# A change to a kernel

A Trainium2 kernel in Tile for eight cores. Each change is traced through the code before it is run; then its result is given, and at the end why.

## The inputs

From the reference program:

~~~python
D_MODEL = 1024
BATCH = 1
SEQ = 512
DEPTH = 1
GRID_W = 64
CTX_LEN = 256
N_MIXERS = 2
RMS_EPS = 1e-6
HG_HEADS = 8
HG_KDIM = D_MODEL // HG_HEADS
HG_VDIM = D_MODEL // HG_HEADS
HG_CHUNK = 64
N_HG = (DEPTH + N_MIXERS - 1) // N_MIXERS
S5_GROUP = 16
S5_GROUPS = D_MODEL // S5_GROUP
S5_STATE = 64
S5_EIG_MAX = -1e-4
S5_DT_MIN = 1e-3
S5_DT_MAX = 1e-1
N_S5 = DEPTH // N_MIXERS
N_EXPERTS = 32
TOP_K = 4
D_FF = D_MODEL
SWIGLU_ALPHA = 1.702
SWIGLU_LIMIT = 7.0
MOE_BLOCK = 128
kernel_name = "hybrid_hgrn2_s5_moe_prefix_dit"
F32 = jnp.float32
_drawn_inputs = setup_float32
def setup_float32(seed: int = 0) -> dict:
    key = jax.random.key(0)
    keys = iter(jax.random.split(key, 40))
    def normal(shape, scale):
        return jax.random.normal(next(keys), shape, F32) * scale
    def gain(shape):
        return 1.0 + normal(shape, 0.02)
    d, g, p, gc = D_MODEL, S5_GROUPS, S5_STATE, S5_GROUP
    n_idx = jnp.arange(p, dtype=F32)
    return {
        "x": normal((BATCH, SEQ, d), 1.0),
        "c": normal((BATCH, d), 1.0),
        "ctx": normal((BATCH, CTX_LEN, d), 1.0),
        "c_ctx": normal((d,), 1.0),
        "mod_w": normal((DEPTH, d, 6 * d), d ** -0.5),
        "mod_b": normal((DEPTH, 6 * d), 0.02),
        "norm1_g": gain((DEPTH, d)),
        "norm2_g": gain((DEPTH, d)),
        "hg_w_in": normal((N_HG, d, 5 * d), d ** -0.5),
        "hg_lb_logits": normal((N_HG + 1, 2, d), 0.1),
        "hg_norm_g": gain((N_HG, d)),
        "hg_w_out": normal((N_HG, d, d), d ** -0.5),
        "s5_a_re": -0.5 + normal((N_S5, 2, g, p), 0.01),
        "s5_a_im": math.pi * n_idx + normal((N_S5, 2, g, p), 0.01),
        "s5_log_dt": jax.random.uniform(next(keys), (N_S5, 2, g), F32, math.log(S5_DT_MIN), math.log(S5_DT_MAX)),
        "s5_b_re": normal((N_S5, g, p, gc), (2 * gc) ** -0.5),
        "s5_b_im": normal((N_S5, g, p, gc), (2 * gc) ** -0.5),
        "s5_c_re": normal((N_S5, 2, g, gc, p), p ** -0.5),
        "s5_c_im": normal((N_S5, 2, g, gc, p), p ** -0.5),
        "s5_d": normal((N_S5, d), 1.0),
        "s5_w_glu": normal((N_S5, d, 2 * d), d ** -0.5),
        "s5_b_glu": normal((N_S5, 2 * d), 0.02),
        "router_w": normal((DEPTH, d, N_EXPERTS), d ** -0.5),
        "router_b": normal((DEPTH, N_EXPERTS), 0.01),
        "moe_w1": normal((DEPTH, N_EXPERTS, d, 2 * D_FF), d ** -0.5),
        "moe_b1": normal((DEPTH, N_EXPERTS, 2 * D_FF), 0.02),
        "moe_w2": normal((DEPTH, N_EXPERTS, D_FF, d), D_FF ** -0.5),
        "moe_b2": normal((DEPTH, N_EXPERTS, d), 0.02),
        "final_g": gain((d,)),
    }
def setup_float32(seed=0):
    import zlib
    import numpy as np
    out = dict(_drawn_inputs(seed))
    spreads = {}
    factors = {'ctx': 3.467,
     'hg_lb_logits': 5.943,
     'router_b': 2.955,
     'moe_b1': 6.654,
     'moe_b2': 8.0,
     'final_g': 2.726}
    for name, (base, spread) in spreads.items():
        noise = np.random.default_rng([zlib.crc32(name.encode()), seed]).standard_normal(out[name].shape)
        drawn = base * np.exp(spread * noise) if base else spread * noise
        out[name] = jnp.asarray(drawn.astype(out[name].dtype))
    for name, factor in factors.items():
        out[name] = (out[name] * factor).astype(out[name].dtype)
    return out
def setup_inputs():
    return {k: jnp.asarray(v).astype(jnp.bfloat16) for k, v in setup_float32(0).items()}
~~~

## The kernel

This version passes the check below. Parts that the changes do not touch are left out, as marked.

~~~python
from concourse import mybir
import concourse.bass as bass
BF = mybir.dt.bfloat16
F32 = mybir.dt.float32
I32 = mybir.dt.int32
ALU = mybir.AluOpType
ACT = mybir.ActivationFunctionType
AX = mybir.AxisListType
ET = mybir.EngineType
G8 = [list(range(8))]
EPS = 1e-6
def input_shard_spec():
    ab = ("core_a", "core_b")
    abh = ("core_a", "core_b", "hbm")
    return {
        "mod_w": (None, None, abh),
        "mod_b": (None, abh),
        "moe_w1": (None, ab, None, None),
        "moe_b1": (None, ab, None),
        "moe_w2": (None, ab, "hbm", None),
    }
def kernel(tc, ins, outs):
    nc = tc.nc
    V, S, P, T = nc.vector, nc.scalar, nc.gpsimd, nc.tensor
    pid = nc.partition_id()
    half = pid % 2
    ftab = nc.dram_tensor("ftab", [512, 1024], BF, kind="Internal")
    ytab = nc.dram_tensor("ytab", [640, 1024], BF, kind="Internal")
    def coll(dst, src, **kw):
        with tc.collective(replica_groups=G8, shared_outs=[dst], sems=1) as cc:
            inc = cc.remote_dma_broadcast_einops(dst, src, remote_sem=cc.sems[0], **kw)
            cc.wait_inc(cc.sems[0], inc, acquire=[dst])
    def bc(ap, shape):
        return ap.to_broadcast(shape)
    with tc.sbuf_pool(name="const", bufs=1) as cp, \
# ... lines 36 to 38 left out
        def ps(dt=F32):
            return pp.tile([128, 512 if dt == F32 else 1024], dt, name="ps", tag="ps")
        W1, W2 = {}, {}
        def alloc_expert(e, pool):
            W1[e] = pool.tile([128, 8, 2, 512], BF, name=f"w1_{e}", tag="w1")
            W2[e] = pool.tile([128, 4, 1024], BF, name=f"w2_{e}", tag="w2")
        def load_pieces(e, i0=0, i1=12):
            src = ins["moe_w1"][0, e].rearrange("(k p) (g c) -> p k g c", p=128, g=2)
            src2 = ins["moe_w2"][0, e].rearrange("(k p) n -> p k n", p=128)
            for i in range(i0, i1):
                if i < 8:
                    k, g = (i % 4) * 2, i // 4
                    nc.sync.dma_start(out=W1[e][:, k:k + 2, g, :],
                                      in_=src[:, k:k + 2, g, bass.ds(half * 512, 512)])
                else:
                    nc.sync.dma_start(out=W2[e][:, i - 8, :], in_=src2[:, i - 8, :])
        def load_expert(e, pool):
            alloc_expert(e, pool)
            load_pieces(e)
        ones_m = cp.tile([128, 128], BF, name="ones_m")
        V.memset(ones_m[:], 1.0)
        epsc = cp.tile([128, 1], F32, name="epsc")
        V.memset(epsc[:], EPS)
        ident = cp.tile([128, 128], BF, name="ident")
        P.affine_select(out=ident[:], in_=ones_m[:], pattern=[[-1, 128]], compare_op=ALU.is_equal,
                        fill=0.0, base=0, channel_multiplier=1)
        identf = cp.tile([128, 128], F32, name="identf")
        P.tensor_copy(identf[:], ident[:])
        vecb = cp.tile([128, 21], F32, name="vecb")
        n1g, n2g, hng = vecb[:, 0:8], vecb[:, 8:16], vecb[:, 16:17]
        mods = cp.tile([128, 8, 12], F32, name="mods")
        modv = mods[:].rearrange("p r (j a) -> p (r j) a", a=2)
        sh1, sc1, g1 = modv[:, 0:8], modv[:, 8:16], modv[:, 16:24, 0]
        sh2, sc2, g2 = modv[:, 24:32, 0], modv[:, 32:40, 0], modv[:, 40:48, 0]
        b2 = cp.tile([32, 1024], BF, name="b2")
        b1t = cp.tile([128, 2, 512], BF, name="b1t")
        fgr = cp.tile([128, 512], BF, name="fgr")
        tri = cp.tile([128, 128], BF, name="tri")
        iod = cp.tile([128, 256], BF, name="iod")
        sel16 = cp.tile([128, 16], BF, name="sel16")
        sele = cp.tile([128, 8, 128], BF, name="sele")
        rc = cp.tile([128, 4, 8, 5], BF, name="rc")
        basep = cp.tile([128, 1], F32, name="basep")
        negm = cp.tile([128, 1], F32, name="negm")
        pairm = cp.tile([128, 2, 64], F32, name="pairm")
        selt = cp.tile([128, 4, 64], BF, name="selt")
        htok = cp.tile([128, 512], F32, name="htok")
        g2r = cp.tile([128, 512], F32, name="g2r")
        wT = cp.tile([32, 64], BF, name="wT")
        wd = cp.tile([64, 4, 2, 8], F32, name="wd")
        wo = cp.tile([128, 4, 8], F32, name="wo")
        def col(ap, n):
            return ap.to_broadcast([128, n])
        with tc.sbuf_pool(name="front", bufs=1) as fp:
            r8 = lambda ap: ap.rearrange("(k p) -> k p", p=128)
            zt = fp.tile([128, 1024], BF, name="zt")
            V.memset(zt[:], 0.0)
            V.memset(b1t[:], 0.0)
            stga = fp.tile([22, 128], BF, name="stga")
            stgb = fp.tile([21, 128], BF, name="stgb")
            nc.scalar.dma_start(out=stga[0:8, :], in_=r8(ins["c"][0]))
            nc.scalar.dma_start(out=stga[8:16, :], in_=r8(ins["c_ctx"][:]))
            nc.scalar.dma_start(out=stga[16:22, :], in_=r8(ins["mod_b"][0]))
            modw = fp.tile([128, 8, 768], BF, name="modw", tag="modw")
            mws = ins["mod_w"][0].rearrange("(k p) n -> p k n", p=128)
            for j in range(0, 768, 256):
                nc.sync.dma_start(out=modw[:, :, j:j + 256], in_=mws[:, :, j:j + 256])
            xr = fp.tile([128, 6, 1024], BF, name="xr", tag="xr")
# ... lines 107 to 117 left out
            at = [fp.tile([128, 12], F32, name=f"at{d}") for d in range(2)]
            smask = [fp.tile([128, 12, 64], BF, name=f"smask{d}") for d in range(2)]
# ... lines 120 to 133 left out
            S.preload_act_table_set("natural_log_exp_and_others")
            def sigmoid(dst, zc, tmp):
                S.activation(tmp, zc, ACT.Exp, scale=-1.0)
                S.activation(tmp, tmp, ACT.Ln, bias=1.0)
                S.activation(dst, tmp, ACT.Exp, scale=-1.0)
            vps = ps(BF)
            T.transpose(vps[:, 0:22], stga[:], ident[0:22, 0:22])
            veca = fp.tile([128, 22], F32, name="veca")
            V.tensor_copy(veca[:], vps[:, 0:22])
            cc_ = fp.tile([128, 16], F32, name="cc_")
            V.tensor_scalar(out=cc_[:], in0=veca[:, 0:16], scalar1=-80.0, scalar2=None, op0=ALU.max)
            sg_c = fp.tile([128, 16], F32, name="sg_c")
            sigmoid(sg_c[:], cc_[:], cc_[:])
            sc_b = fp.tile([128, 4, 8], BF, name="sc_b")
            scf = sc_b[:].rearrange("p a k -> p (a k)")
            V.tensor_tensor(out=sg_c[:], in0=sg_c[:], in1=veca[:, 0:16], op=ALU.mult)
            V.tensor_copy(scf[:, 0:16], sg_c[:])
            V.tensor_tensor(out=scf[:, 16:32], in0=sg_c[:], in1=scf[:, 0:16], op=ALU.subtract)
            mps = ps()
            for j in range(6):
                for k in range(8):
                    T.matmul(mps[:, j * 4:j * 4 + 4], lhsT=modw[:, k, j * 128:(j + 1) * 128], rhs=sc_b[:, :, k],
                             start=(k == 0), stop=(k == 7))
            mod_mine = fp.tile([128, 6, 2], F32, name="mod_mine")
# ... lines 158 to 161 left out
            win = fp.tile([128, 8, 5, 128], BF, name="win")
# ... lines 163 to 167 left out
            xo = fp.tile([64, 1024], BF, name="xo")
            nc.sync.dma_start(out=xo[:], in_=ins["x"][0, bass.ds(pid * 64, 64), :])
            wout = fp.tile([128, 8, 1024], BF, name="wout")
# ... lines 171 to 173 left out
            rwb = fp.tile([128, 8, 32], BF, name="rwb")
            nc.sync.dma_start(out=rwb[:], in_=ins["router_w"][0].rearrange("(k p) e -> p k e", p=128))
            rbb = fp.tile([64, 32], BF, name="rbb")
# ... lines 177 to 189 left out
            ssq = fp.tile([128, 6], F32, name="ssq")
            rst = fp.tile([128, 6], F32, name="rst")
            xpl = [ps(BF) for _ in range(4)]
            xpc = [ps(BF) for _ in range(2)]
            for t in range(6):
# ... lines 195 to 198 left out
                if t in (1, 3):
                    junkv = fp.tile([128, 1024], BF, name="junkv")
                    V.scalar_tensor_tensor(out=junkv[:], in0=xr[:, t, :], scalar=1.0, in1=xr[:, t, :], op0=ALU.mult,
                                           op1=ALU.mult, accum_out=ssq[:, t:t + 1])
                else:
                    junk = fp.tile([128, 1024], BF, name="junk", tag="sqx")
                    S.activation(junk[:], xr[:, t, :], ACT.Square, accum_out=ssq[:, t:t + 1])
            Rb = fp.tile([128, 768], F32, name="Rb")
            Rps = [ps(), ps()]
            for i, (t0, t1) in enumerate(((0, 4), (4, 6))):
                S.activation(rst[:, t0:t1], ssq[:, t0:t1], ACT.Ln, scale=1.0 / 1024, bias=epsc[:])
                S.activation(rst[:, t0:t1], rst[:, t0:t1], ACT.Exp, scale=-0.5)
                for t in range(t0, t1):
                    T.matmul(Rps[i][:, (t - t0) * 128:(t - t0 + 1) * 128], lhsT=col(rst[:, t:t + 1], 128), rhs=identf[:],
                             start=True, stop=True)
                S.activation(Rb[:, t0 * 128:t1 * 128], Rps[i][:, 0:(t1 - t0) * 128], ACT.Copy)
            vpb = ps(BF)
            T.transpose(vpb[:, 0:21], stgb[:], ident[0:21, 0:21])
            V.tensor_copy(vecb[:], vpb[:, 0:21])
            lb0, lb1 = vecb[:, 17:19], vecb[:, 19:21]
            lbm = fp.tile([128, 2], F32, name="lbm")
            V.tensor_tensor(out=lbm[:], in0=lb0, in1=lb1, op=ALU.max)
            lbe = fp.tile([128, 2, 2], F32, name="lbe")
            V.tensor_tensor(out=lbe[:], in0=vecb[:, 17:21].rearrange("p (l d) -> p l d", d=2),
                            in1=bc(lbm[:].rearrange("p (o d) -> p o d", o=1), [128, 2, 2]), op=ALU.subtract)
            S.activation(lbe[:], lbe[:], ACT.Exp)
            lbs = fp.tile([128, 2], F32, name="lbs")
            V.tensor_tensor(out=lbs[:], in0=lbe[:, 0], in1=lbe[:, 1], op=ALU.add)
            V.reciprocal(lbs[:], lbs[:])
            omb = fp.tile([128, 2], F32, name="omb")
            V.tensor_tensor(out=omb[:], in0=lbe[:, 1], in1=lbs[:], op=ALU.mult)
            lb = fp.tile([128, 2], F32, name="lb")
            V.tensor_tensor(out=lb[:], in0=lbe[:, 0], in1=lbs[:], op=ALU.mult)
            nomb = fp.tile([128, 2], F32, name="nomb")
            V.tensor_scalar(out=nomb[:], in0=omb[:], scalar1=-1.0, scalar2=None, op0=ALU.mult)
            s1 = fp.tile([128, 8, 2], F32, name="s1")
            V.scalar_tensor_tensor(out=s1[:], in0=sc1, scalar=1.0,
                                   in1=bc(n1g.rearrange("p (k o) -> p k o", o=1), [128, 8, 2]),
                                   op0=ALU.add, op1=ALU.mult)
            shb = fp.tile([128, 8, 2, 2], BF, name="shb")
            V.tensor_copy(shb[:, :, 0, :], sh1)
            V.tensor_tensor(out=shb[:, :, 1, :], in0=sh1, in1=shb[:, :, 0, :], op=ALU.subtract)
            s2 = fp.tile([128, 8], F32, name="s2")
            xT = fp.tile([128, 8, 768], BF, name="xT")
            tmpc = fp.tile([128, 8, 256], F32, name="tmpc", tag="modw")
            for k in range(8):
                V.scalar_tensor_tensor(out=xT[:, k, 0:512], in0=xpl[k // 2][:, (k % 2) * 512:(k % 2) * 512 + 512],
                                       scalar=s1[:, k, 0:1], in1=Rb[:, 0:512], op0=ALU.mult, op1=ALU.mult)
                S.activation(tmpc[:, k, :], xpc[k // 4][:, (k % 4) * 256:(k % 4) * 256 + 256], ACT.Copy,
                             scale=s1[:, k, 1:2])
                P.tensor_tensor(out=xT[:, k, 512:768], in0=tmpc[:, k, :], in1=Rb[:, 512:768], op=ALU.mult)
            V.scalar_tensor_tensor(out=s2[:], in0=sc2, scalar=1.0, in1=n2g, op0=ALU.add, op1=ALU.mult)
            bia = fp.tile([128, 5, 2], F32, name="bia")
            def bias_of(g0, g1_):
                bps = ps()
                for g in range(g0, g1_):
                    for k in range(8):
                        T.matmul(bps[:, (g - g0) * 4:(g - g0) * 4 + 4], lhsT=win[:, k, g, :],
                                 rhs=shb[:, k].rearrange("p a b -> p (a b)"), start=(k == 0), stop=(k == 7))
                bpv = bps[:, 0:(g1_ - g0) * 4].rearrange("p (g a b) -> p g a b", a=2, b=2)
                V.tensor_copy(bia[:, g0:g1_], bpv[:, :, 0])
                V.tensor_tensor(out=bia[:, g0:g1_], in0=bia[:, g0:g1_], in1=bpv[:, :, 1], op=ALU.add)
            def proj(g, lo, hi):
                p = ps()
                for k in range(8):
                    T.matmul(p[:, 0:hi - lo], lhsT=win[:, k, g, :], rhs=xT[:, k, lo:hi], start=(k == 0), stop=(k == 7))
                return p
            def clampz(dst, p, g, a, n):
                V.tensor_scalar(out=dst, in0=p[:, 0:n], scalar1=bia[:, g, a:a + 1], scalar2=-80.0, op0=ALU.add, op1=ALU.max)
            zc = [fp.tile([128, 768], F32, name=f"zc{d}") for d in range(2)]
            zq = fp.tile([128, 512], F32, name="zq", tag="zq")
            zg = fp.tile([128, 512], F32, name="zg", tag="zt")
            sgm = [fp.tile([128, 768], F32, name=f"sgm{d}") for d in range(2)]
            lf = zc
            kk = [fp.tile([128, 768], BF, name=f"kk{d}") for d in range(2)]
            qp = [fp.tile([128, 512], BF, name=f"qp{d}") for d in range(2)]
            kp = [fp.tile([128, 768], BF, name=f"kp{d}") for d in range(2)]
            kpT = [fp.tile([128, 6, 128], BF, name=f"kpT{d}") for d in range(2)]
            Aall = [fp.tile([128, 12], F32, name=f"A{d}") for d in range(2)]
            ee = [fp.tile([128, 768], BF, name=f"ee{d}") for d in range(2)]
            eq = [fp.tile([128, 512], BF, name=f"eq{d}") for d in range(2)]
            orders = [[8, 9, 10, 11] + list(range(8)), [11, 10, 9, 8] + list(range(7, -1, -1))]
            bdl = fp.tile([128, 4, 768], F32, name="bdl", tag="xr")
            ref, lst = (31, 32), (63, 0)
            def gate_act(d):
                sigmoid(sgm[d][:], zc[d][:], zc[d][:])
                S.activation(lf[d][:], sgm[d][:], ACT.Ln, scale=omb[:, d:d + 1], bias=lb[:, d:d + 1])
                P.tensor_scalar(out=kk[d][:], in0=sgm[d][:], scalar1=nomb[:, d:d + 1], scalar2=omb[:, d:d + 1],
                                op0=ALU.mult, op1=ALU.add)
            def bview(d):
                return bdl[:, d * 2, :].rearrange("p (c t) -> p c t", t=64)
            def dview(d):
                return bdl[:, d * 2 + 1, :].rearrange("p (c t) -> p c t", t=64)
            def scan(d):
                bf_, sm = bdl[:, d * 2, :], smask[d][:].rearrange("p c t -> p (c t)")
                if d == 0:
                    V.tensor_tensor_scan(bf_, sm, lf[d][:], 0.0, ALU.mult, ALU.add)
                else:
                    V.tensor_tensor_scan(bf_[:, ::-1], sm[:, ::-1], lf[d][:, ::-1], 0.0, ALU.mult, ALU.add)
            def delta(d):
                V.tensor_tensor(out=dview(d), in0=bview(d), in1=bc(bview(d)[:, :, ref[d]:ref[d] + 1], [128, 12, 64]),
                                op=ALU.subtract)
                S.activation(ee[d][:], bdl[:, d * 2 + 1, :], ACT.Exp, scale=-1.0)
                S.activation(eq[d][:], bdl[:, d * 2 + 1, 0:512], ACT.Exp)
            def chunk_decay(d):
                def setA(dst, src, n):
                    V.tensor_tensor(out=at[d][:, dst:dst + n], in0=bview(d)[:, dst:dst + n, ref[d]],
                                    in1=dview(d)[:, src:src + n, lst[d]], op=ALU.add)
                if d == 0:
                    setA(9, 8, 3)
                    setA(0, 11, 1)
                    setA(1, 0, 7)
                else:
                    setA(8, 9, 3)
                    setA(7, 8, 1)
                    setA(0, 1, 7)
                S.activation(Aall[d][:], at[d][:], ACT.Exp)
            def kprime(d):
                V.tensor_tensor(out=kp[d][:], in0=kk[d][:], in1=ee[d][:], op=ALU.mult)
                tp = ps(BF)
                for t in range(6):
                    T.transpose(tp[:, t * 128:(t + 1) * 128], kp[d][:, t * 128:(t + 1) * 128], ident[:])
                S.activation(kpT[d][:].rearrange("p t c -> p (t c)"), tp[:, 0:768], ACT.Copy)
# ... lines 322 to 337 left out
            def silu(dst, z, nm, tag):
                e_ = fp.tile([128, 512], F32, name=nm, tag=tag)
                S.activation(e_[:], z, ACT.Exp, scale=-1.0)
                P.tensor_scalar(out=e_[:], in0=e_[:], scalar1=1.0, scalar2=1.0, op0=ALU.add, op1=ALU.mult)
                def fin_():
                    V.reciprocal(e_[:], e_[:])
                    V.tensor_tensor(out=dst, in0=z, in1=e_[:], op=ALU.mult)
                return fin_
            qs = fp.tile([128, 512], BF, name="qs")
            q_div = silu(qs[:], zq[:], "eq_", "sqx")
            vv = fp.tile([128, 6, 128], BF, name="vv")
# ... lines 349 to 359 left out
            vb = fp.tile([128, 2, 128], F32, name="vb")
# ... lines 361 to 371 left out
            ucx = [ps(), ps()]
            ul = [[ps(), ps()], None]
            def Uap(d, c):
                hh = c % 2
                if c >= 8:
                    i = d * 2 + (c - 8) // 2
                    return ucx[hh][:, i * 128:(i + 1) * 128]
                return ul[d][hh][:, (c // 2) * 128:(c // 2 + 1) * 128]
            def Umm(d):
                for c in orders[d][:-1]:
                    sl = slice((c % 2) * 64, (c % 2) * 64 + 64)
                    T.matmul(Uap(d, c), lhsT=kpT[d][sl, c // 2, :], rhs=vv[sl, c // 2, :], start=True, stop=True)
            X = [[fp.tile([128, 128], F32, name=f"X{d}{i}") for i in range(2)] for d in range(2)]
            Tst = [fp.tile([128, 8, 128], BF, name=f"T{d}", tag=("win", "xT")[d]) for d in range(2)]
            scs = fp.tile([128, 2, 4, 64], BF, name="scs")
            def step(d, i):
                c = orders[d][i]
                A = Aall[d][:, c:c + 1]
                Xi, Xo = X[d][i % 2], X[d][(i + 1) % 2]
                if c < 8:
                    if d == 0 or i % 2 == 0:
                        S.activation(Tst[d][:, c, :], Xi[:], ACT.Copy, scale=A)
                    else:
                        P.tensor_scalar(out=Tst[d][:, c, :], in0=Xi[:], scalar1=A, scalar2=None, op0=ALU.mult)
                if i == 0:
                    V.tensor_copy(Xo[:], Uap(d, c))
                elif i < 11:
                    V.scalar_tensor_tensor(out=Xo[:], in0=Xi[:], scalar=A, in1=Uap(d, c), op0=ALU.mult, op1=ALU.add)
# ... lines 400 to 405 left out
            gs = fp.tile([128, 512], F32, name="gs", tag="sgm0")
            g_div = silu(gs[:], zg[:], "eg_", "junkv")
            cmask = fp.tile([128, 2, 4, 64], BF, name="cmask")
# ... lines 409 to 415 left out
            sel = fp.tile([128, 8, 16], BF, name="sel")
# ... lines 417 to 423 left out
            for i in range(2):
                P.tensor_tensor(out=pairm[:, i, :], in0=identf[:, 0:64], in1=identf[:, 64:128], op=ALU.add)
            rwf = fp.tile([128, 8, 32], F32, name="rwf")
            P.tensor_copy(rwf[:], rwb[:])
# ... lines 428 to 447 left out
            op_ = [ps(), ps()]
            first = [True, True]
            for c in range(8):
                hh = c % 2
# ... lines 452 to 462 left out
            o_sb = fp.tile([128, 4, 2, 64], F32, name="o_sb", tag="zq")
            osq = fp.tile([128, 4, 2, 64], BF, name="osq", tag="osq")
# ... lines 465 to 472 left out
            lno = fp.tile([128, 512], F32, name="lno", tag="sqx")
            S.activation(lno[:], msp[:], ACT.Ln, scale=1.0 / 128, bias=epsc[:])
            S.activation(lno[:], lno[:], ACT.Exp, scale=-0.5)
            og = fp.tile([128, 512], BF, name="og", tag="osq")
            V.tensor_tensor(out=og[:], in0=o_sb[:].rearrange("p c h t -> p (c h t)"), in1=lno[:], op=ALU.mult)
            V.tensor_reduce(out=sel16[:], in_=sel[:].rearrange("p r u -> p u r"), axis=AX.X, op=ALU.max)
            P.memset(selt[:], 0.0)
            for t in range(4):
                P.tensor_copy(selt[:, t, :].rearrange("p (u t) -> p t u", t=4)[:, t, :], sel16[:])
            oa = fp.tile([128, 8, 64], BF, name="oa")
            coll(oa[:], og[:], rearrange="R p (S s) -> S p R s")
            hT = fp.tile([128, 8, 64], F32, name="hT", tag="xr")
            xt = ps(BF)
            for k in range(8):
                T.transpose(xt[:, k * 64:(k + 1) * 64], xo[:, k * 128:(k + 1) * 128], ident[0:64, 0:64])
            V.tensor_copy(hT[:].rearrange("p k s -> p (k s)"), xt[:, 0:512])
            s2r = fp.tile([128, 512], F32, name="s2r", tag="Rb")
            sh2r = fp.tile([128, 512], F32, name="sh2r", tag="modw")
            for src, dst in ((s2[:], s2r), (sh2, sh2r), (g2, g2r)):
                rp = ps()
                for k in range(8):
                    T.matmul(rp[(k // 4) * 64:(k // 4) * 64 + 64, (k % 4) * 128:(k % 4) * 128 + 128],
                             lhsT=col(src[:, k:k + 1], 64), rhs=identf[:], start=True, stop=True)
                S.activation(dst[:], rp[:], ACT.Copy)
            rb2 = fp.tile([64, 32], F32, name="rb2")
            rp = ps()
            for k in range(8):
                T.matmul(rp[0:64, 0:32], lhsT=col(sh2[:, k:k + 1], 64), rhs=rwf[:, k, :], start=(k == 0), stop=(k == 7))
            V.tensor_tensor(out=rb2[:], in0=rp[0:64, 0:32], in1=rbb[:], op=ALU.add)
# ... lines 502 to 504 left out
            for m in range(8):
                for h in range(8):
                    T.matmul(yp[:, m * 64:(m + 1) * 64], lhsT=wout[:, h, m * 128:(m + 1) * 128], rhs=oa[:, h, :],
                             start=(h == 0), stop=(h == 7))
            k1b = lambda ap: bc(ap.rearrange("p (k o) -> p k o", o=1), [128, 8, 64])
            yt = fp.tile([128, 8, 64], F32, name="yt", tag="zc0")
            V.tensor_tensor(out=yt[:], in0=yp[:].rearrange("p (k s) -> p k s", s=64), in1=k1b(g1), op=ALU.mult)
            V.tensor_tensor(out=hT[:], in0=hT[:], in1=yt[:], op=ALU.add)
            hsq_ = fp.tile([128, 8, 64], BF, name="hsq_", tag="sgm1")
            S.activation(hsq_[:], hT[:], ACT.Square)
            hs2 = fp.tile([128, 8, 64], F32, name="hs2", tag="zc1")
            V.tensor_tensor(out=hs2[:], in0=hT[:], in1=k1b(s2[:]), op=ALU.mult)
            rsp = ps()
            for i in range(2):
# ... lines 519 to 528 left out
            r2 = fp.tile([128, 1], F32, name="r2")
            S.activation(r2[:], rsp[:, 0:1], ACT.Ln, scale=1.0 / 1024, bias=epsc[:])
            S.activation(r2[:], r2[:], ACT.Exp, scale=-0.5)
            lg = fp.tile([64, 32], F32, name="lg")
            V.scalar_tensor_tensor(out=lg[:], in0=lp[0:64, 0:32], scalar=r2[0:64, :], in1=rb2[:], op0=ALU.mult, op1=ALU.add)
            mx = fp.tile([64, 8], F32, name="mx")
            V.max(mx[:], lg[:])
            nmx = fp.tile([64, 1], F32, name="nmx")
            V.tensor_scalar(out=nmx[:], in0=mx[:, 0:1], scalar1=-1.0, scalar2=None, op0=ALU.mult)
            ex = fp.tile([64, 32], F32, name="ex")
            S.activation(ex[:], lg[:], ACT.Exp, bias=nmx[:])
            ft = fp.tile([128, 512], F32, name="ft", tag="sgm0")
            V.scalar_tensor_tensor(out=ft[:], in0=hps[:], scalar=r2[:], in1=s2r[:], op0=ALU.mult, op1=ALU.mult)
            exm = fp.tile([64, 32], F32, name="exm")
            V.scalar_tensor_tensor(out=exm[:], in0=lg[:], scalar=mx[:, 3:4], in1=ex[:], op0=ALU.is_ge, op1=ALU.mult)
            es = fp.tile([64, 1], F32, name="es")
            V.tensor_reduce(out=es[:], in_=exm[:], axis=AX.X, op=ALU.add)
            V.reciprocal(es[:], es[:])
            V.tensor_scalar(out=wd[:], in0=bc(exm[:].rearrange("p (g o e) -> p g o e", o=1, e=8), [64, 4, 2, 8]),
                            scalar1=es[:], scalar2=None, op0=ALU.mult)
            ftok = fp.tile([128, 512], BF, name="ftok", tag="win")
            V.tensor_tensor(out=ftok[:], in0=ft[:], in1=sh2r[:], op=ALU.add)
            S.activation(htok[:], hps[:], ACT.Copy)
            S.preload_act_table_set("sigmoid_and_others")
            fv = ftab[:].rearrange("(r s) (h c) -> r h s c", r=8, h=2)
            with tc.collective(replica_groups=G8, shared_outs=[wo[:], fv], sems=2) as cc:
                i0 = cc.remote_dma_broadcast_einops(wo[:], wd[:].rearrange("p g d e -> p (g d e)"), remote_sem=cc.sems[0],
                                                    rearrange="R (u t) (S e) -> S (R u) t e", sizes=dict(t=4))
                i1 = cc.remote_dma_broadcast_einops(fv, ftok[:], remote_sem=cc.sems[1],
                                                    repeat="R (h s) c -> S R h s c", sizes=dict(h=2))
                cc.wait_inc(cc.sems[0], i0, acquire=[wo[:]])
                cc.wait_inc(cc.sems[1], i1, acquire=[fv])
            wb = fp.tile([64, 32], BF, name="wb")
            V.tensor_copy(wb[:].rearrange("p (g e) -> p g e", e=8), wd[:, :, 0, :])
            wtp = ps(BF)
            T.transpose(wtp[0:32, 0:64], wb[:], ident[0:64, 0:64])
            V.tensor_copy(wT[:], wtp[0:32, 0:64])
        with tc.sbuf_pool(name="wB", bufs=3) as wpb, tc.sbuf_pool(name="mid", bufs=1) as mp, \
                tc.sbuf_pool(name="moe", bufs=1) as xp:
            M = mp.tile([128, 4, 8], F32, name="M")
            V.tensor_scalar(out=M[:], in0=wo[:], scalar1=0.0, scalar2=None, op0=ALU.is_gt)
            pre = mp.tile([128, 5, 8], F32, name="pre")
# ... lines 571 to 573 left out
            totb = mp.tile([128, 8], BF, name="totb")
# ... lines 575 to 578 left out
            pos = mp.tile([128, 4, 8], F32, name="pos")
# ... lines 580 to 585 left out
            cnt = mp.tile([1, 8], I32, name="cnt")
            V.tensor_copy(cnt[:], cps[0:1, 8:16])
            gix, six, wsx = {}, {}, {}
            FIX = [None]
            def xt_(shape, dt, name, tag, bufs):
                d = FIX[0]
                if d is None:
                    return xp.tile(shape, dt, name=name, tag=tag, bufs=bufs)
                if name not in d:
                    d[name] = xp.tile(shape, dt, name=name, tag=tag + "x", bufs=1)
                return d[name]
            def ps_(nm, dt=F32):
                d = FIX[0]
                if d is None:
                    return ps(dt)
                if nm not in d:
                    d[nm] = ps(dt)
                return d[nm]
            def mkidx(es_, c0, nc_, tag):
                n = len(es_)
                w = 128 * nc_
                ip = ps_("hp0")
                if c0:
                    pc = xt_([128, 4, n], F32, "pc", "pc", 1)
                    V.tensor_scalar(out=pc[:], in0=pos[:, :, es_[0]:es_[0] + n], scalar1=-128.0 * c0, scalar2=None,
                                    op0=ALU.add)
                else:
                    pc = pos[:, :, es_[0]:es_[0] + n]
                for i, e in enumerate(es_):
                    Pd = xt_([128, 4, w], BF, "Pd%d" % nc_, "Pd%d" % nc_, 2)
                    for t in range(4):
                        V.tensor_scalar(out=Pd[:, t, :], in0=iod[:, 0:w],
                                                          scalar1=pc[:, t, i:i + 1], scalar2=None, op0=ALU.is_equal)
                    for c in range(nc_):
                        o = (c * n + i) * 5
                        for t in range(4):
                            T.matmul(ip[:, o:o + 5], lhsT=Pd[:, t, c * 128:c * 128 + 128], rhs=rc[:, t, e, :],
                                     start=(t == 0), stop=(t == 3))
                m = n * nc_
                iv = xt_([128, m, 5], F32, "iv", "iv" + tag, 1)
                V.tensor_copy(iv[:].rearrange("p n f -> p (n f)"), ip[:, 0:m * 5])
                t2 = xt_([128, m], F32, "t2", "t2" + tag, 1)
                V.tensor_tensor(out=t2[:], in0=iv[:, :, 0], in1=iv[:, :, 1], op=ALU.add)
                gi = xt_([128, m], I32, "gi", "gi" + tag, 1)
                V.tensor_copy(gi[:], t2[:])
                V.scalar_tensor_tensor(out=t2[:], in0=iv[:, :, 2], scalar=negm[:], in1=t2[:], op0=ALU.mult, op1=ALU.add)
                si = xt_([128, m], I32, "si", "si" + tag, 1)
                V.tensor_scalar(out=si[:], in0=t2[:], scalar1=basep[:], scalar2=None, op0=ALU.add)
                ws = xt_([128, m], F32, "ws", "ws" + tag, 1)
                V.tensor_tensor(out=ws[:], in0=iv[:, :, 3], in1=iv[:, :, 4], op=ALU.add)
                for c in range(nc_):
                    for i, e in enumerate(es_):
                        j = c * n + i
                        gix[e, c0 + c], six[e, c0 + c], wsx[e, c0 + c] = gi[:, j:j + 1], si[:, j:j + 1], ws[:, j:j + 1]
                return gi
            XG, XE, AC, AT = {}, {}, {}, {}
            gl = xp.tile([128, 512], F32, name="gl")
            sg = xp.tile([128, 512], F32, name="sg")
            li = xp.tile([128, 512], F32, name="li")
            xg_ = [xp.tile([128, 1024], BF, name=f"xg{i}") for i in range(3)]
            xe_ = [xp.tile([128, 8, 128], BF, name=f"xe{i}") for i in range(3)]
            ac_ = [xp.tile([128, 512], BF, name=f"ac{i}") for i in range(3)]
            aT_ = [xp.tile([128, 4, 128], BF, name=f"aT{i}") for i in range(3)]
            ye_ = [xp.tile([128, 1024], BF, name=f"ye{i}") for i in range(2)]
            def stG(e, c):
                xg = XG[e, c] = xg_[e % 2 if c == 0 else 2]
                P.indirect_dma_start(xg[:], None, ftab[:], bass.IndirectOffsetOnAxis(ap=gix[e, c], axis=0))
            def stT(e, c):
                xg = XG[e, c]
                tp = ps_("tp", BF)
                for k in range(8):
                    T.transpose(tp[:, k * 128:(k + 1) * 128], xg[:, k * 128:(k + 1) * 128], ident[:])
                xe = XE[e, c] = xe_[e % 2 if c == 0 else 2]
                V.tensor_copy(xe[:].rearrange("p k s -> p (k s)"), tp[:])
            def up(e, c, g):
                hp = ps_("hp%d" % g)
                T.matmul(hp[:], lhsT=sele[:, e, :], rhs=b1t[:, g, :], start=True, stop=False)
                for k in range(8):
                    T.matmul(hp[:], lhsT=XE[e, c][:, k, :], rhs=W1[e][:, k, g, :], start=False, stop=(k == 7))
                return hp
            def stA(e, c):
                hp = up(e, c, 0)
                V.tensor_scalar(out=gl[:], in0=hp[:], scalar1=7.0, scalar2=None, op0=ALU.min)
                S.activation(sg[:], gl[:], ACT.Sigmoid, scale=1.702)
                V.tensor_tensor(out=gl[:], in0=gl[:], in1=sg[:], op=ALU.mult)
                hp = up(e, c, 1)
                V.tensor_scalar(out=li[:], in0=hp[:], scalar1=7.0, scalar2=-7.0, op0=ALU.min, op1=ALU.max)
                ac = AC[e, c] = ac_[e % 2 if c == 0 else 2]
                V.scalar_tensor_tensor(out=ac[:], in0=li[:], scalar=1.0, in1=gl[:], op0=ALU.add, op1=ALU.mult)
            def stB0(e, c):
                ac = AC[e, c]
                ap_ = ps_("tp", BF)
                for j in range(4):
                    T.transpose(ap_[:, j * 128:(j + 1) * 128], ac[:, j * 128:(j + 1) * 128], ident[:])
                aT = AT[e, c] = aT_[e % 2 if c == 0 else 2]
                V.tensor_copy(aT[:].rearrange("p j s -> p (j s)"), ap_[:, 0:512])
            def stB1(e, c):
                aT = AT[e, c]
                ye = ye_[(e + c) % 2]
                for h in range(2):
                    y2 = ps_("hp%d" % h)
                    for j in range(4):
                        T.matmul(y2[:], lhsT=aT[:, j, :], rhs=W2[e][:, j, h * 512:(h + 1) * 512],
                                 start=(j == 0), stop=(j == 3))
                    S.activation(ye[:, h * 512:(h + 1) * 512], y2[:], ACT.Copy, scale=wsx[e, c])
                P.indirect_dma_start(ytab[:], bass.IndirectOffsetOnAxis(ap=six[e, c], axis=0), ye[:], None,
                                     compute_op=ALU.add)
            mkidx([0], 0, 2, "s")
            stG(0, 0)
            gi1 = mkidx([1, 2], 0, 2, "t")
            stG(1, 0)
            stG(0, 1)
            stT(0, 0)
# ... lines 699 to 702 left out
            N = {}
            def guard(e, c):
                return tc.If(N[e] > 128 * c)
            XF = {}
            def more(e, c):
                with guard(e, c):
                    mkidx([e], c, 1, "x")
                    stG(e, c)
                    stT(e, c)
                    stA(e, c)
                    stB0(e, c)
                    stB1(e, c)
                    if c < 3:
                        more(e, c + 1)
            def extraA(e):
                FIX[0] = XF
                with guard(e, 1):
                    stT(e, 1)
                    stA(e, 1)
                FIX[0] = None
            def extraB(e):
                FIX[0] = XF
                with guard(e, 1):
                    stB0(e, 1)
                    stB1(e, 1)
                    more(e, 2)
                FIX[0] = None
# ... lines 730 to 754 left out
            yr = wpa.tile([128, 4, 1024], BF, name="yr", tag="w2")
# ... lines 756 to 765 left out
            hf = mp.tile([128, 512], F32, name="hf")
            V.tensor_tensor(out=hf[:], in0=fin[:], in1=g2r[:], op=ALU.mult)
            V.tensor_tensor(out=hf[:], in0=hf[:], in1=htok[:], op=ALU.add)
            hsq = mp.tile([128, 512], BF, name="hsq")
            hss = mp.tile([128, 1], F32, name="hss")
# ... lines 771 to 773 left out
            r3 = mp.tile([128, 1], F32, name="r3")
            S.activation(r3[:], ssp[:, 0:1], ACT.Ln, scale=1.0 / 1024, bias=epsc[:])
            S.activation(r3[:], r3[:], ACT.Exp, scale=-0.5)
            ob = [mp.tile([128, 256], BF, name=f"ob{i}") for i in range(2)]
# ... lines 778 to 780 left out
            oall = wpa.tile([128, 4, 1024], BF, name="oall", tag="w2")
# ... lines 782 to 789 left out
~~~

## The check

Each version is built for the chip and then run in the instruction-level simulator with its race detector on. The run must end, and the outputs must be finite and agree with the reference within bounds. A version can fail by a data race, a semaphore race, a deadlock, NaN or inf, wrong values, a read of memory that it has not written, or a refusal by the build. The simulator fills memory that was never written with NaN and refuses most reads of bytes that still belong to an earlier tile. Tile gives a tile its slot at its first write; tiles of one tag take their slots in the order in which the code first writes them, while other ready work may be reordered; a deadlock over slots is found when the kernel is built.

## Change 1, to the kernel above

~~~diff
--- before.py
+++ after.py
@@ -38,6 +38,10 @@
             tc.manual_schedule(engines={ET.PE, ET.Activation, ET.DVE, ET.Pool, ET.SP}):
         def ps(dt=F32):
             return pp.tile([128, 512 if dt == F32 else 1024], dt, name="ps", tag="ps")
+        def warm(n):
+            p = ps()
+            for _ in range(n):
+                T.matmul(p[:], lhsT=ones_m[:], rhs=zb[:], start=True, stop=True)
         W1, W2 = {}, {}
         def alloc_expert(e, pool):
             W1[e] = pool.tile([128, 8, 2, 512], BF, name=f"w1_{e}", tag="w1")
@@ -57,6 +61,8 @@
             load_pieces(e)
         ones_m = cp.tile([128, 128], BF, name="ones_m")
         V.memset(ones_m[:], 1.0)
+        zb = cp.tile([128, 512], BF, name="zb")
+        V.memset(zb[:], 0.0)
         epsc = cp.tile([128, 1], F32, name="epsc")
         V.memset(epsc[:], EPS)
         ident = cp.tile([128, 128], BF, name="ident")
@@ -96,9 +102,9 @@
             V.memset(b1t[:], 0.0)
             stga = fp.tile([22, 128], BF, name="stga")
             stgb = fp.tile([21, 128], BF, name="stgb")
-            nc.scalar.dma_start(out=stga[0:8, :], in_=r8(ins["c"][0]))
+            nc.sync.dma_start(out=stga[0:8, :], in_=r8(ins["c"][0]))
             nc.scalar.dma_start(out=stga[8:16, :], in_=r8(ins["c_ctx"][:]))
-            nc.scalar.dma_start(out=stga[16:22, :], in_=r8(ins["mod_b"][0]))
+            P.dma_start(out=stga[16:22, :], in_=r8(ins["mod_b"][0]))
             modw = fp.tile([128, 8, 768], BF, name="modw", tag="modw")
             mws = ins["mod_w"][0].rearrange("(k p) n -> p k n", p=128)
             for j in range(0, 768, 256):
@@ -136,6 +142,7 @@
                 S.activation(tmp, zc, ACT.Exp, scale=-1.0)
                 S.activation(tmp, tmp, ACT.Ln, bias=1.0)
                 S.activation(dst, tmp, ACT.Exp, scale=-1.0)
+            warm(7)
             vps = ps(BF)
             T.transpose(vps[:, 0:22], stga[:], ident[0:22, 0:22])
             veca = fp.tile([128, 22], F32, name="veca")
@@ -149,6 +156,7 @@
             V.tensor_tensor(out=sg_c[:], in0=sg_c[:], in1=veca[:, 0:16], op=ALU.mult)
             V.tensor_copy(scf[:, 0:16], sg_c[:])
             V.tensor_tensor(out=scf[:, 16:32], in0=sg_c[:], in1=scf[:, 0:16], op=ALU.subtract)
+            warm(9)
             mps = ps()
             for j in range(6):
                 for k in range(8):
@@ -187,6 +195,9 @@
             for e in range(2):
                 load_expert(e, wpa)
             alloc_expert(2, wpa)
+            vpb = ps(BF)
+            T.transpose(vpb[:, 0:21], stgb[:], ident[0:21, 0:21])
+            V.tensor_copy(vecb[:], vpb[:, 0:21])
             ssq = fp.tile([128, 6], F32, name="ssq")
             rst = fp.tile([128, 6], F32, name="rst")
             xpl = [ps(BF) for _ in range(4)]
@@ -212,25 +223,6 @@
                     T.matmul(Rps[i][:, (t - t0) * 128:(t - t0 + 1) * 128], lhsT=col(rst[:, t:t + 1], 128), rhs=identf[:],
                              start=True, stop=True)
                 S.activation(Rb[:, t0 * 128:t1 * 128], Rps[i][:, 0:(t1 - t0) * 128], ACT.Copy)
-            vpb = ps(BF)
-            T.transpose(vpb[:, 0:21], stgb[:], ident[0:21, 0:21])
-            V.tensor_copy(vecb[:], vpb[:, 0:21])
-            lb0, lb1 = vecb[:, 17:19], vecb[:, 19:21]
-            lbm = fp.tile([128, 2], F32, name="lbm")
-            V.tensor_tensor(out=lbm[:], in0=lb0, in1=lb1, op=ALU.max)
-            lbe = fp.tile([128, 2, 2], F32, name="lbe")
-            V.tensor_tensor(out=lbe[:], in0=vecb[:, 17:21].rearrange("p (l d) -> p l d", d=2),
-                            in1=bc(lbm[:].rearrange("p (o d) -> p o d", o=1), [128, 2, 2]), op=ALU.subtract)
-            S.activation(lbe[:], lbe[:], ACT.Exp)
-            lbs = fp.tile([128, 2], F32, name="lbs")
-            V.tensor_tensor(out=lbs[:], in0=lbe[:, 0], in1=lbe[:, 1], op=ALU.add)
-            V.reciprocal(lbs[:], lbs[:])
-            omb = fp.tile([128, 2], F32, name="omb")
-            V.tensor_tensor(out=omb[:], in0=lbe[:, 1], in1=lbs[:], op=ALU.mult)
-            lb = fp.tile([128, 2], F32, name="lb")
-            V.tensor_tensor(out=lb[:], in0=lbe[:, 0], in1=lbs[:], op=ALU.mult)
-            nomb = fp.tile([128, 2], F32, name="nomb")
-            V.tensor_scalar(out=nomb[:], in0=omb[:], scalar1=-1.0, scalar2=None, op0=ALU.mult)
             s1 = fp.tile([128, 8, 2], F32, name="s1")
             V.scalar_tensor_tensor(out=s1[:], in0=sc1, scalar=1.0,
                                    in1=bc(n1g.rearrange("p (k o) -> p k o", o=1), [128, 8, 2]),
@@ -248,6 +240,22 @@
                              scale=s1[:, k, 1:2])
                 P.tensor_tensor(out=xT[:, k, 512:768], in0=tmpc[:, k, :], in1=Rb[:, 512:768], op=ALU.mult)
             V.scalar_tensor_tensor(out=s2[:], in0=sc2, scalar=1.0, in1=n2g, op0=ALU.add, op1=ALU.mult)
+            lb0, lb1 = vecb[:, 17:19], vecb[:, 19:21]
+            lbm = fp.tile([128, 2], F32, name="lbm")
+            V.tensor_tensor(out=lbm[:], in0=lb0, in1=lb1, op=ALU.max)
+            lbe = fp.tile([128, 2, 2], F32, name="lbe")
+            V.tensor_tensor(out=lbe[:], in0=vecb[:, 17:21].rearrange("p (l d) -> p l d", d=2),
+                            in1=bc(lbm[:].rearrange("p (o d) -> p o d", o=1), [128, 2, 2]), op=ALU.subtract)
+            S.activation(lbe[:], lbe[:], ACT.Exp)
+            lbs = fp.tile([128, 2], F32, name="lbs")
+            V.tensor_tensor(out=lbs[:], in0=lbe[:, 0], in1=lbe[:, 1], op=ALU.add)
+            V.reciprocal(lbs[:], lbs[:])
+            omb = fp.tile([128, 2], F32, name="omb")
+            V.tensor_tensor(out=omb[:], in0=lbe[:, 1], in1=lbs[:], op=ALU.mult)
+            lb = fp.tile([128, 2], F32, name="lb")
+            V.tensor_tensor(out=lb[:], in0=lbe[:, 0], in1=lbs[:], op=ALU.mult)
+            nomb = fp.tile([128, 2], F32, name="nomb")
+            V.tensor_scalar(out=nomb[:], in0=omb[:], scalar1=-1.0, scalar2=None, op0=ALU.mult)
             bia = fp.tile([128, 5, 2], F32, name="bia")
             def bias_of(g0, g1_):
                 bps = ps()
@@ -337,12 +345,8 @@
             delta(0)
             def silu(dst, z, nm, tag):
                 e_ = fp.tile([128, 512], F32, name=nm, tag=tag)
-                S.activation(e_[:], z, ACT.Exp, scale=-1.0)
-                P.tensor_scalar(out=e_[:], in0=e_[:], scalar1=1.0, scalar2=1.0, op0=ALU.add, op1=ALU.mult)
-                def fin_():
-                    V.reciprocal(e_[:], e_[:])
-                    V.tensor_tensor(out=dst, in0=z, in1=e_[:], op=ALU.mult)
-                return fin_
+                sigmoid(e_[:], z, e_[:])
+                return lambda: V.tensor_tensor(out=dst, in0=z, in1=e_[:], op=ALU.mult)
             qs = fp.tile([128, 512], BF, name="qs")
             q_div = silu(qs[:], zq[:], "eq_", "sqx")
             vv = fp.tile([128, 6, 128], BF, name="vv")
@@ -369,6 +373,26 @@
                                 in1=bc(vb[:, a:a + 1, :], [128, t1 - t0, 128]), op=ALU.add)
             chunk_decay(0)
             clampz(zg[:], pg, 4, 0, 512)
+            rwf = fp.tile([128, 8, 32], F32, name="rwf")
+            P.tensor_copy(rwf[:], rwb[:])
+            hT = fp.tile([128, 8, 64], F32, name="hT", tag="zc0")
+            xt = ps(BF)
+            for k in range(8):
+                T.transpose(xt[:, k * 64:(k + 1) * 64], xo[:, k * 128:(k + 1) * 128], ident[0:64, 0:64])
+            V.tensor_copy(hT[:].rearrange("p k s -> p (k s)"), xt[:, 0:512])
+            s2r = fp.tile([128, 512], F32, name="s2r", tag="Rb")
+            sh2r = fp.tile([128, 512], F32, name="sh2r", tag="modw")
+            for src, dst in ((s2[:], s2r), (sh2, sh2r), (g2, g2r)):
+                rp = ps()
+                for k in range(8):
+                    T.matmul(rp[(k // 4) * 64:(k // 4) * 64 + 64, (k % 4) * 128:(k % 4) * 128 + 128],
+                             lhsT=col(src[:, k:k + 1], 64), rhs=identf[:], start=True, stop=True)
+                S.activation(dst[:], rp[:], ACT.Copy)
+            rb2 = fp.tile([64, 32], F32, name="rb2")
+            rp = ps()
+            for k in range(8):
+                T.matmul(rp[0:64, 0:32], lhsT=col(sh2[:, k:k + 1], 64), rhs=rwf[:, k, :], start=(k == 0), stop=(k == 7))
+            V.tensor_tensor(out=rb2[:], in0=rp[0:64, 0:32], in1=rbb[:], op=ALU.add)
             ucx = [ps(), ps()]
             ul = [[ps(), ps()], None]
             def Uap(d, c):
@@ -423,8 +447,6 @@
                             fill=0.0, base=0, channel_multiplier=1)
             for i in range(2):
                 P.tensor_tensor(out=pairm[:, i, :], in0=identf[:, 0:64], in1=identf[:, 64:128], op=ALU.add)
-            rwf = fp.tile([128, 8, 32], F32, name="rwf")
-            P.tensor_copy(rwf[:], rwb[:])
             step(0, 4)
             chunk_decay(1)
             step(0, 5)
@@ -445,6 +467,10 @@
                 step(1, j)
                 if j == 5:
                     V.tensor_tensor(out=scs[:], in0=scv, in1=cmask[:], op=ALU.mult)
+            V.tensor_reduce(out=sel16[:], in_=sel[:].rearrange("p r u -> p u r"), axis=AX.X, op=ALU.max)
+            P.memset(selt[:], 0.0)
+            for t in range(4):
+                P.tensor_copy(selt[:, t, :].rearrange("p (u t) -> p t u", t=4)[:, t, :], sel16[:])
             op_ = [ps(), ps()]
             first = [True, True]
             for c in range(8):
@@ -475,30 +501,8 @@
             S.activation(lno[:], lno[:], ACT.Exp, scale=-0.5)
             og = fp.tile([128, 512], BF, name="og", tag="osq")
             V.tensor_tensor(out=og[:], in0=o_sb[:].rearrange("p c h t -> p (c h t)"), in1=lno[:], op=ALU.mult)
-            V.tensor_reduce(out=sel16[:], in_=sel[:].rearrange("p r u -> p u r"), axis=AX.X, op=ALU.max)
-            P.memset(selt[:], 0.0)
-            for t in range(4):
-                P.tensor_copy(selt[:, t, :].rearrange("p (u t) -> p t u", t=4)[:, t, :], sel16[:])
             oa = fp.tile([128, 8, 64], BF, name="oa")
             coll(oa[:], og[:], rearrange="R p (S s) -> S p R s")
-            hT = fp.tile([128, 8, 64], F32, name="hT", tag="xr")
-            xt = ps(BF)
-            for k in range(8):
-                T.transpose(xt[:, k * 64:(k + 1) * 64], xo[:, k * 128:(k + 1) * 128], ident[0:64, 0:64])
-            V.tensor_copy(hT[:].rearrange("p k s -> p (k s)"), xt[:, 0:512])
-            s2r = fp.tile([128, 512], F32, name="s2r", tag="Rb")
-            sh2r = fp.tile([128, 512], F32, name="sh2r", tag="modw")
-            for src, dst in ((s2[:], s2r), (sh2, sh2r), (g2, g2r)):
-                rp = ps()
-                for k in range(8):
-                    T.matmul(rp[(k // 4) * 64:(k // 4) * 64 + 64, (k % 4) * 128:(k % 4) * 128 + 128],
-                             lhsT=col(src[:, k:k + 1], 64), rhs=identf[:], start=True, stop=True)
-                S.activation(dst[:], rp[:], ACT.Copy)
-            rb2 = fp.tile([64, 32], F32, name="rb2")
-            rp = ps()
-            for k in range(8):
-                T.matmul(rp[0:64, 0:32], lhsT=col(sh2[:, k:k + 1], 64), rhs=rwf[:, k, :], start=(k == 0), stop=(k == 7))
-            V.tensor_tensor(out=rb2[:], in0=rp[0:64, 0:32], in1=rbb[:], op=ALU.add)
             V.tensor_copy(W1[2][0:1, 0, 0, 0:1], oa[0:1, 0, 0:1])
             load_pieces(2, 0, 6)
             yp = ps()
@@ -507,13 +511,14 @@
                     T.matmul(yp[:, m * 64:(m + 1) * 64], lhsT=wout[:, h, m * 128:(m + 1) * 128], rhs=oa[:, h, :],
                              start=(h == 0), stop=(h == 7))
             k1b = lambda ap: bc(ap.rearrange("p (k o) -> p k o", o=1), [128, 8, 64])
-            yt = fp.tile([128, 8, 64], F32, name="yt", tag="zc0")
+            yt = fp.tile([128, 8, 64], F32, name="yt", tag="zc1")
             V.tensor_tensor(out=yt[:], in0=yp[:].rearrange("p (k s) -> p k s", s=64), in1=k1b(g1), op=ALU.mult)
             V.tensor_tensor(out=hT[:], in0=hT[:], in1=yt[:], op=ALU.add)
-            hsq_ = fp.tile([128, 8, 64], BF, name="hsq_", tag="sgm1")
+            hsq_ = fp.tile([128, 8, 64], BF, name="hsq_", tag="xr")
             S.activation(hsq_[:], hT[:], ACT.Square)
-            hs2 = fp.tile([128, 8, 64], F32, name="hs2", tag="zc1")
+            hs2 = fp.tile([128, 8, 64], F32, name="hs2", tag="sgm1")
             V.tensor_tensor(out=hs2[:], in0=hT[:], in1=k1b(s2[:]), op=ALU.mult)
+            warm(6)
             rsp = ps()
             for i in range(2):
                 for k in range(8):
@@ -537,8 +542,6 @@
             V.tensor_scalar(out=nmx[:], in0=mx[:, 0:1], scalar1=-1.0, scalar2=None, op0=ALU.mult)
             ex = fp.tile([64, 32], F32, name="ex")
             S.activation(ex[:], lg[:], ACT.Exp, bias=nmx[:])
-            ft = fp.tile([128, 512], F32, name="ft", tag="sgm0")
-            V.scalar_tensor_tensor(out=ft[:], in0=hps[:], scalar=r2[:], in1=s2r[:], op0=ALU.mult, op1=ALU.mult)
             exm = fp.tile([64, 32], F32, name="exm")
             V.scalar_tensor_tensor(out=exm[:], in0=lg[:], scalar=mx[:, 3:4], in1=ex[:], op0=ALU.is_ge, op1=ALU.mult)
             es = fp.tile([64, 1], F32, name="es")
@@ -546,23 +549,21 @@
             V.reciprocal(es[:], es[:])
             V.tensor_scalar(out=wd[:], in0=bc(exm[:].rearrange("p (g o e) -> p g o e", o=1, e=8), [64, 4, 2, 8]),
                             scalar1=es[:], scalar2=None, op0=ALU.mult)
+            ft = fp.tile([128, 512], F32, name="ft", tag="sgm0")
+            V.scalar_tensor_tensor(out=ft[:], in0=hps[:], scalar=r2[:], in1=s2r[:], op0=ALU.mult, op1=ALU.mult)
             ftok = fp.tile([128, 512], BF, name="ftok", tag="win")
             V.tensor_tensor(out=ftok[:], in0=ft[:], in1=sh2r[:], op=ALU.add)
             S.activation(htok[:], hps[:], ACT.Copy)
             S.preload_act_table_set("sigmoid_and_others")
             fv = ftab[:].rearrange("(r s) (h c) -> r h s c", r=8, h=2)
-            with tc.collective(replica_groups=G8, shared_outs=[wo[:], fv], sems=2) as cc:
-                i0 = cc.remote_dma_broadcast_einops(wo[:], wd[:].rearrange("p g d e -> p (g d e)"), remote_sem=cc.sems[0],
-                                                    rearrange="R (u t) (S e) -> S (R u) t e", sizes=dict(t=4))
-                i1 = cc.remote_dma_broadcast_einops(fv, ftok[:], remote_sem=cc.sems[1],
-                                                    repeat="R (h s) c -> S R h s c", sizes=dict(h=2))
-                cc.wait_inc(cc.sems[0], i0, acquire=[wo[:]])
-                cc.wait_inc(cc.sems[1], i1, acquire=[fv])
+            coll(wo[:], wd[:].rearrange("p g d e -> p (g d e)"), rearrange="R (u t) (S e) -> S (R u) t e", sizes=dict(t=4))
+            coll(fv, ftok[:], repeat="R (h s) c -> S R h s c", sizes=dict(h=2))
             wb = fp.tile([64, 32], BF, name="wb")
             V.tensor_copy(wb[:].rearrange("p (g e) -> p g e", e=8), wd[:, :, 0, :])
             wtp = ps(BF)
             T.transpose(wtp[0:32, 0:64], wb[:], ident[0:64, 0:64])
             V.tensor_copy(wT[:], wtp[0:32, 0:64])
+            warm(10)
         with tc.sbuf_pool(name="wB", bufs=3) as wpb, tc.sbuf_pool(name="mid", bufs=1) as mp, \
                 tc.sbuf_pool(name="moe", bufs=1) as xp:
             M = mp.tile([128, 4, 8], F32, name="M")
@@ -692,9 +693,11 @@
                                      compute_op=ALU.add)
             mkidx([0], 0, 2, "s")
             stG(0, 0)
+            warm(6)
             gi1 = mkidx([1, 2], 0, 2, "t")
             stG(1, 0)
             stG(0, 1)
+            warm(4)
             stT(0, 0)
             P.tensor_copy(W1[2][0:1, 4, 1, 0:1], gi1[0:1, 0:1])
             load_pieces(2, 6)
~~~

### Trace

1. The diff in order.
- `warm(n)`: one `ps()` bank, n matmuls from `ones_m` and the new `zb`.
- `zb`: [128, 512] BF in `const`, memset to 0.
- Two `stga` loads move to the SP and Pool queues.
- `warm(7)` and `warm(9)` join the conditioning code.
- The `vpb`/`vecb` block moves ahead of `xpl`; the `lb*`, `omb`, `nomb` block moves after `s2`.
- `silu` becomes exp, ln, exp on ScalarE, with one multiply left for later.
- `rwf`, `hT` (tag `zc0`), `s2r`, `sh2r`, `g2r` and `rb2` move before `ucx`.
- `sel16`/`selt` move before `op_`.
- `yt` takes tag `zc1`, `hsq_` takes `xr`, `hs2` takes `sgm1`; `warm(6)` is added.
- `ft` moves below `wd`; the two-semaphore collective becomes two `coll` calls; `warm(10)` is added.
- `warm(6)` and `warm(4)` stand between the first index and gather steps.

2. Are the warm operands legal and written? `V.memset(ones_m[:], 1.0)` and `V.memset(zb[:], 0.0)` stand before every call. The shapes are lhsT [128, 128], rhs [128, 512] and output 512 fp32 = 2048 bytes, one bank. Each matmul has start=True, so trip 0, trip 3 and trip 6 of `warm(7)` each overwrite. The Trainium skill's PSUM page says a first_mm matmul clears bits over its own bank and the quadrants it writes. The tile owns its bank, so no open group there loses its bits. Nothing reads the result, and the tile is released after its last matmul.

3. Can the new `ps` tiles exhaust the banks? `warm` holds one bank, and its matmuls read only `ones_m` and `zb`. `vpb` is copied out by `V.tensor_copy(vecb[:], ...)` before `xpl` is created. The next group is 4 + 2 + 2 = 8 tiles, as before, and `vpb` no longer needs a ninth allocation behind `Rps`. The moved group is `xt`, three `rp` and a last `rp`. Each has its evacuation printed right after it: V for `xt` and the last `rp`, ScalarE for the three. They can go back before `ucx` and `ul` ask for four. No evacuation depends on a later TensorE instruction.

4. `stga`: do three queues write overlapping rows? The rows are 0:8, 8:16 and 16:22, disjoint, and the transpose waits for all three through the tile's dependencies. No DMA casts: BF inputs go into a BF tile. `stgb` is loaded in left-out lines; its name and tile are unchanged.

5. Does anything read `vecb` or `lb` too early? `n1g` feeds `s1`, and `vecb` is now copied earlier than before. Outside the moved block, `omb`, `lb` and `nomb` are first read in `gate_act`, whose definition stands below the new place. `bias_of` and `proj` use none of them.

6. Is the new `silu` finite and equal? On paper, at z = -80, exp(80) = 5.5e34 is below the fp32 limit; ln(1 + that) = 80; exp(-80) is a normal number. At z = 0: 1, then ln 2, then 0.5. At large z: about 0, 0, 1. That is the sigmoid, and the returned lambda multiplies by z, with dst `qs` or `gs` as before. `clampz` bounds `zg` at -80. Exp and Ln share the loaded set, so there is no missing-table read. The in-place chain stays on one tile, which Tile tracks.

7. `hT` in `zc0`: is `zc[0]` still needed? `lf = zc`, and `scan(0)` is the last printed reader of `lf[0]`. `delta(0)` stands above `silu` and reads `bview(0)`, which `scan(0)` writes, so that scan precedes the new `hT` write. Its 2048 bytes fit in the 3072-byte slot. `yt`, formerly in `zc0`, moves to `zc1`, so it does not wait on the live `hT`. That would have been a slot deadlock, since `yt` is read together with `hT`.

8. The other tags. `hsq_` follows `bdl` in `xr`, and the printed `bdl` readers are in delta and decay code before `op_`. `hs2` follows `sgm[1]`, read last by `gate_act(1)`. `yt` follows `lf[1]`, read by `scan(1)`. `s2r` follows `Rb`, whose last printed readers are the `xT` loop; `sh2r` follows `tmpc`, read by Pool in that loop. Both precede the moved block, and it feeds neither reader, so no cycle arises. Left-out lines could hold another tile of these tags; the printed lines show none.

9. Do the moved reads have their data? `rwf` reads `rwb`, `hT` reads `xo`, and `rb2` reads `rbb` and `rwf`; all are loaded or written above. `s2`, `sh2` and `g2` come from `mods` and `vecb`. `sel` is declared and filled before the moved `sel16`, and Pool's `selt` copies wait for VectorE through `sel16`.

10. Collectives: can the two calls mix increments? Each `coll` opens its own collective with one semaphore, broadcasts, and waits for its own count, acquiring its own destination. `wo` and `fv` are disjoint. The source `ftok` depends on `ft` and `sh2r`, not on `wo`, and each core's `wo` broadcast stands ahead of the first wait, so that wait does not block its own peers. `rearrange`, `repeat` and `sizes` pass through `**kw` unchanged. The `oa` exchange already uses this form, with a dependency order that is the same on all cores.

11. Space during `front`, in bytes. `const` with 32-byte padding: 15520, plus 1024 for `zb`. Experts 0, 1 and 2 in `wpa`: 3 × 24576 = 73728. Printed `front` tiles, taking each tag at its largest: about 120640 for the large ones (`wout` 16384, `modw`, `xr` and `xT` 12288 each, `win` 10240, the rest) and 1792 for small ones. The total is 15520 + 1024 + 73728 + 122432 = 212704, against about 212,800, so only about 100 bytes remain. The retagged tiles enlarge no slot. Any untagged tile in the left-out lines would cut into this, so this is the thin place.

12. MoE warms: does `gix` or a gather change? `warm` touches neither `FIX` nor `XG`. `mkidx` still evacuates `ip` before its bank is reused.

13. Weighing. No printed line leaves a value unwritten, a bank stuck or a semaphore shared. The riskiest new access is the early `hT` write into `zc0`, closed by `scan(0)` feeding `delta(0)` above it and by `yt` moving to `zc1`. The remaining doubt is the SBUF total, where the printed tiles still fit. The forecast is a pass.

Verdict before the run: it passes the check (chance of passing: 77 in 100).

### Result

The version passed the check.

## Why change 1 passed

A near version deadlocked:

~~~text
concourse.bass_interp.DeadlockException: Deadlock detected!
Tile hT_685 (needed by I-695, InstTensorCopy from kernel.py::382) is waiting for a slot of tag 'xr' of pool 'front' (bufs=1); all of that tag's slots are held by bdl_482.
If the tiles on a line above must be live at the same time, raise bufs= for their tag or give some of them another tag.
Core 0, ins I-738, InstTensorTensor from kernel.py::395 deadlocked waiting for instruction I-695, InstTensorCopy from kernel.py::382 to start in instruction I-738
Core 0, ins I-761, InstTensorTensor from kernel.py::349 deadlocked waiting for instruction I-738, InstTensorTensor from kernel.py::395 to start in instruction I-761
[cut]
~~~

From that version to this one:

~~~diff
--- before.py
+++ after.py
@@ -376,5 +376,5 @@
             rwf = fp.tile([128, 8, 32], F32, name="rwf")
             P.tensor_copy(rwf[:], rwb[:])
-            hT = fp.tile([128, 8, 64], F32, name="hT", tag="xr")
+            hT = fp.tile([128, 8, 64], F32, name="hT", tag="zc0")
             xt = ps(BF)
             for k in range(8):
@@ -512,10 +512,10 @@
                              start=(h == 0), stop=(h == 7))
             k1b = lambda ap: bc(ap.rearrange("p (k o) -> p k o", o=1), [128, 8, 64])
-            yt = fp.tile([128, 8, 64], F32, name="yt", tag="zc0")
+            yt = fp.tile([128, 8, 64], F32, name="yt", tag="zc1")
             V.tensor_tensor(out=yt[:], in0=yp[:].rearrange("p (k s) -> p k s", s=64), in1=k1b(g1), op=ALU.mult)
             V.tensor_tensor(out=hT[:], in0=hT[:], in1=yt[:], op=ALU.add)
-            hsq_ = fp.tile([128, 8, 64], BF, name="hsq_", tag="sgm1")
+            hsq_ = fp.tile([128, 8, 64], BF, name="hsq_", tag="xr")
             S.activation(hsq_[:], hT[:], ACT.Square)
-            hs2 = fp.tile([128, 8, 64], F32, name="hs2", tag="zc1")
+            hs2 = fp.tile([128, 8, 64], F32, name="hs2", tag="sgm1")
             V.tensor_tensor(out=hs2[:], in0=hT[:], in1=k1b(s2[:]), op=ALU.mult)
             warm(6)
~~~

The easiest place to break was the early `hT`. It is written by `V.tensor_copy(hT[:]...)` before the later `chunk_decay(1)`, which still reads `bdl` through `bview(1)` and `dview(1)`. `bdl` holds the only slot of tag `xr`.

In the near version `hT` had tag `xr`, and the message says `hT_685` waits for the slot held by `bdl_482`. VectorE then stands still. I-738 (by line count the `rb2` add) waits for I-695, and I-761 (by line count the `silu` multiply) waits for I-738. The adds in `setA` of `chunk_decay(1)`, which read `bdl`, are VectorE instructions printed below the `hT` copy, so they stand behind it and the slot is never freed; the message is cut before it names them.

The line that keeps this version right is `hT = fp.tile([128, 8, 64], F32, name="hT", tag="zc0")`. The slot's earlier tile is `lf[0]`, whose last printed reader is `scan(0)`. It feeds `delta(0)`, which stands above the new write.

`hT` now stays live in `zc0` until after `yt` is added to it, so `yt` had to leave that tag. It takes `zc1`, `hs2` takes `sgm1`, and `hsq_` takes `xr` late, after `chunk_decay(1)`. The deciding rule, one slot for a tag with bufs=1, given at first write and freed only after the last access, comes from the message and Tile's stated slot rule.

On a chip. No chip run of this version is shown, and a pass in the simulator leaves that open.

The trace in hindsight. Step 7 decided it: `scan(0)` is done with `lf[0]` before `hT`, and `yt` must not share `zc0`. Step 8 cleared the other tags, but did not say that `bdl` is still live at the place where `hT` is now written, which is what the near version's run shows. The byte sum of step 11 recounts to 15520 + 1024 + 73728 + 122432 = 212704, leaving only about 100 bytes. Steps 4, 8 and 11 leaned in part on left-out lines: the `stgb` loads, the call of `scan(1)`, unseen tiles and the size of `wpa`. The pass settles the open doubts about slots and space.

To carry over. When a tile's first write moves earlier in a bufs=1 pool under `manual_schedule`, check that every access on the same engine to the tile now holding its tag comes before the new write in that engine's order, that no access to it on another engine waits for the new write or for work behind it, and that no later tile of the new tag is needed while the moved one is live.
